# A change to a kernel

A Trainium2 kernel in Tile for eight cores. Each change is traced through the code before it is run; then its result is given, and at the end why.

## The inputs

From the reference program:

~~~python
D_MODEL = 2048
BATCH = 1
SEQ = 256
DEPTH = 2
N_META = 16
EPS = 1e-6
ATT_HEADS = 8
QK_NOPE = 128
QK_ROPE = 64
V_DIM = 128
Q_LORA = 512
KV_LORA = 256
ROPE_THETA = 10000.0
Q_BLOCK = 128
ATT_WIDTH = ATT_HEADS * V_DIM
SSM_GROUP = 16
SSM_WIDTH = D_MODEL - ATT_WIDTH
SSM_GROUPS = SSM_WIDTH // SSM_GROUP
SSM_STATE = 64
DT_MIN = 1e-3
DT_MAX = 1e-1
MIX_WIDTH = ATT_WIDTH + SSM_WIDTH
IN_COLS = Q_LORA + KV_LORA + QK_ROPE + SSM_WIDTH
D_FF = 5632
N_EXPERTS = 8
TOP_K = 2
D_FF_EXPERT = 1408
N_DENSE = (DEPTH + 1) // 2
N_MOE = DEPTH // 2
kernel_name = "hybrid_mla_s5_moe_encoder"
F32 = jnp.float32
~~~

The reference program's inputs, by name, type and shape, before any split over the cores:

~~~text
x: bfloat16 [1, 256, 2048]
meta_tokens: bfloat16 [16, 2048]
mix_norm: bfloat16 [2, 2048]
w_in: bfloat16 [2, 2048, 1856]
q_norm: bfloat16 [2, 512]
w_uq: bfloat16 [2, 512, 1536]
kv_norm: bfloat16 [2, 256]
w_ukv: bfloat16 [2, 256, 2048]
ssm_lambda_re: bfloat16 [2, 2, 64, 64]
ssm_lambda_im: bfloat16 [2, 2, 64, 64]
ssm_log_step: bfloat16 [2, 2, 64]
ssm_b_re: bfloat16 [2, 2, 64, 64, 16]
ssm_b_im: bfloat16 [2, 2, 64, 64, 16]
ssm_c_re: bfloat16 [2, 2, 64, 16, 64]
ssm_c_im: bfloat16 [2, 2, 64, 16, 64]
ssm_d: bfloat16 [2, 1024]
ssm_w_glu: bfloat16 [2, 1024, 1024]
attn_out_norm: bfloat16 [2, 1024]
ssm_out_norm: bfloat16 [2, 1024]
w_out: bfloat16 [2, 2048, 2048]
ffn_norm: bfloat16 [2, 2048]
dense_w_gate: bfloat16 [1, 2048, 5632]
dense_w_up: bfloat16 [1, 2048, 5632]
dense_w_down: bfloat16 [1, 5632, 2048]
moe_router: bfloat16 [1, 2048, 8]
moe_w_gate: bfloat16 [1, 8, 2048, 1408]
moe_w_up: bfloat16 [1, 8, 2048, 1408]
moe_w_down: bfloat16 [1, 8, 1408, 2048]
final_norm: bfloat16 [2048]
~~~

## The kernel

This version passes the check below. Parts that the changes do not touch are left out, as marked.

~~~python
import math
import numpy as np
from concourse import mybir
import concourse.bass as bass
F16 = mybir.dt.float16
BF = mybir.dt.bfloat16
F32 = mybir.dt.float32
U16 = mybir.dt.uint16
ALU = mybir.AluOpType
AF = mybir.ActivationFunctionType
AX = mybir.AxisListType
L = 272
META = 16
EPS = 1e-6
G8 = [list(range(8))]
R1, R2, R3, S, P = 0, 45056, 90112, 114688, 136960
MAGIC = 12582912.0
TWO_PI = 6.283185
def input_shard_spec():
    c8 = ("core_a", "core_b", "hbm")
    return {
        "w_uq": (None, None, c8),
# ... lines 23 to 43 left out
def _rope_consts():
    inv = 10000.0 ** (-np.arange(0, 64, 2, dtype=np.float64) / 64)
    ang = inv[:, None] * np.arange(L, dtype=np.float64)[None, :]
    c, s = np.cos(ang), np.sin(ang)
    cs = np.concatenate([c, c, s, s], 0)
    cd = np.concatenate([c, c, c, c], 0)
    sd = np.concatenate([s, s, s, s], 0)
    return cs, cd, sd
def kernel(tc, ins, outs):
    nc = tc.nc
    out = outs[0]
    V, A, PE, GP, SP = nc.vector, nc.scalar, nc.tensor, nc.gpsimd, nc.sync
# ... lines 56 to 62 left out
    NT = np.stack([nE, nE, nF, nF]).reshape(1, -1).repeat(128, 0)
    NM = np.stack([nE, nF]).reshape(1, -1).repeat(128, 0)
# ... lines 65 to 70 left out
    c4 = np.concatenate([(kk_[:, None] < kk_[None, :]).astype(np.float16), np.ones((128, 128), np.float16), np.tile(kk_[None, :].astype(np.float16), (128, 1))], 1)
# ... lines 72 to 75 left out
    rows = np.arange(832)
# ... lines 77 to 92 left out
    with tc.manual_schedule(engines={mybir.EngineType.SP, mybir.EngineType.PE, mybir.EngineType.DVE, mybir.EngineType.Activation, mybir.EngineType.Pool}), tc.sbuf_pool(name="main", bufs=1) as pool, tc.psum_pool(name="ps", bufs=8) as pp:
        cnt = [0]
        def T(off, shape, dt, name):
            cnt[0] += 1
            return pool.tile(list(shape), dt, offset=off, name=f"{name}_{cnt[0]}", tag=f"{name}_{cnt[0]}")
        def PS():
            cnt[0] += 1
            return pp.tile([128, 512], F32, name="ps", tag="ps")
        def mm(o, l, r, st, sp):
            PE.matmul(o, lhsT=l, rhs=r, start=st, stop=sp)
        def warm(n):
            if not n:
                return
            wps = PS()
            for _ in range(n):
                mm(wps[:, :], I16[:], I16[:].unsqueeze(1).to_broadcast([128, 4, 128]), True, True)
        def xchg(dst, src, repeat=None, rearrange=None):
            with tc.collective(replica_groups=G8, shared_outs=[dst], sems=1) as cc:
                (recv,) = cc.sems
                inc = cc.remote_dma_broadcast_einops(dst.bitcast(U16), src.bitcast(U16), remote_sem=recv, repeat=repeat, rearrange=rearrange)
                cc.wait_inc(recv, inc, acquire=[dst])
        class Multi:
            def __init__(self, dsts):
                self.cm = tc.collective(replica_groups=G8, shared_outs=dsts, sems=len(dsts))
                self.cc = self.cm.__enter__()
                self.sems = list(self.cc.sems)
            def send(self, dst, src, **kw):
                sem = self.sems.pop(0)
                inc = self.cc.remote_dma_broadcast_einops(dst.bitcast(U16), src.bitcast(U16), remote_sem=sem, **kw)
                self.cc.wait_inc(sem, inc, acquire=[dst])
                if not self.sems:
                    self.cm.__exit__(None, None, None)
        def xchgs(items):
            with tc.collective(replica_groups=G8, shared_outs=[d for d, *_ in items], sems=len(items)) as cc:
                incs = []
                for sem, (d, prep, kw) in zip(cc.sems, items):
                    srcap = prep()
                    incs.append(cc.remote_dma_broadcast_einops(d.bitcast(U16), srcap.bitcast(U16), remote_sem=sem, **kw))
                for sem, inc, (d, *_) in zip(cc.sems, incs, items):
                    cc.wait_inc(sem, inc, acquire=[d])
        gdump = nc.dram_tensor("gdump", [16, 4], F16, kind="Internal")
        gcnt = [0]
        def gate(t):
            g = gcnt[0]
            gcnt[0] += 1
            SP.dma_start(out=gdump[g:g + 1, 0:2], in_=t)
        pof = [P + 57184]
        def small(shape, dt, name):
            n = int(np.prod(shape[1:])) * (4 if dt == F32 else 2)
            t = T(pof[0], shape, dt, name)
            pof[0] += (n + 31) // 32 * 32
            assert pof[0] <= 196608 - 512
            return t
# ... lines 146 to 152 left out
        XS = R2 + 28672
# ... lines 154 to 162 left out
        A.dma_start(out=ldt[:], in_=ins["ssm_log_step"].rearrange("l d g -> (l d g)").unsqueeze(0).to_broadcast([128, 32]))
        A.dma_start(out=C2[:], in_=d_c2[:, :])
        A.dma_start(out=gb[:], in_=ins["mix_norm"][0].rearrange("(k p) -> k p", p=128))
        PH = C2[:, 0:4]
        NT4 = C2[:, 4:68].rearrange("p (tj d) -> p tj d", d=2)
        NM2 = C2[:, 68:100].rearrange("p (tj d) -> p tj d", d=2)
        RJ = C2[:, 100:135]
        SGN = C2[:, 135:136]
        HPI = C2[:, 136:137]
        MHALF = C2[:, 137:145]
        ident = C1[:, 0:128]
        CS = C1[:, 128:400]
        C3 = T(P + 1600, [128, 544], F32, "c3")
        COSD, SIND = C3[:, 0:272], C3[:, 272:544]
# ... lines 177 to 180 left out
        IBF = T(P + 4544, [128, 128], BF, "ibf")
# ... lines 182 to 186 left out
        H = T(P + 4800, [128, 2, L], F32, "h")
        smw = {}
        def load_win(l, part):
            w = smw.setdefault(l, {})
            if part == 0:
                w["win"] = T(S, [128, 16, 232], BF, "win")
            wi = ins["w_in"][l].rearrange("(k p) f -> p k f", p=128)
            for h in range(2):
                ks = slice(8 * h, 8 * h + 8)
                if part == 0:
                    SP.dma_start(out=w["win"][:, ks, 0:104], in_=wi[:, ks, bass.ds(pid * 104, 104)])
                else:
                    SP.dma_start(out=w["win"][:, ks, 104:232], in_=wi[:, ks, bass.ds(pid * 128 + 832, 128)])
# ... lines 200 to 212 left out
        def load_glu(l):
            w = smw[l]
            w["wglu"] = T(S + 15616, [128, 8, 128], BF, "wglu")
            SP.dma_start(out=w["wglu"][:], in_=ins["ssm_w_glu"][l].rearrange("(k p) f -> p k f", p=128))
            w["wout"] = T(S + 7424, [128, 16, 256], BF, "wout")
            for h in range(4):
                SP.dma_start(out=w["wout"][:, 4 * h:4 * h + 4, :], in_=ins["w_out"][l, 512 * h:512 * h + 512].rearrange("(k p) f -> p k f", p=128))
        rawb = T(P + 36832, [64, 2, 1024], BF, "rawb")
        rawc = T(R3 + 14848, [64, 16, 2, 64], BF, "rawc")
        def load_raw(i):
            nm = ("ssm_b_re", "ssm_b_im", "ssm_c_re", "ssm_c_im")[i]
            r = slice(32 * (i % 2), 32 * (i % 2) + 32)
            for dup in range(2):
                if i < 2:
                    SP.dma_start(out=rawb[r, dup, :], in_=ins[nm].rearrange("l d g a b -> (l d g) (a b)"))
                else:
                    SP.dma_start(out=rawc[r, :, dup, :], in_=ins[nm].rearrange("l d g a b -> (l d g) a b"))
        gsc = nc.dram_tensor("gsc", [2, 832], BF, kind="Internal")
# ... lines 231 to 242 left out
        def load_w0(k0, k1):
            for k in range(k0, k1):
                ksl = slice(128 * k, 128 * k + 128)
                SP.dma_start(out=W0[k // 8][:, k % 8, 0:704], in_=ins["dense_w_gate"][0, ksl, :])
                SP.dma_start(out=W0[k // 8][:, k % 8, 768:1408], in_=ins["dense_w_up"][0, ksl, 0:640])
        def load_w0_tail():
            for h in range(2):
                SP.dma_start(out=W0[h][:, :, 704:768], in_=ins["dense_w_up"][0, 1024 * h:1024 * h + 1024, 640:704].rearrange("(k p) f -> p k f", p=128))
        prm_b = small([128, 2, 8], BF, "prm_b")
        prm = small([128, 2, 8], F32, "prm")
# ... lines 253 to 256 left out
        def load_prm():
            for l in range(2):
                SP.dma_start(out=prm_b[0:104, l, 0:1], in_=gsc[l, bass.ds(pid * 104, 104)].unsqueeze(1))
        def load_prm2():
            for l in range(2):
                SP.dma_start(out=prm_b[:, l, 1:2], in_=ins["attn_out_norm"][l].unsqueeze(1))
                SP.dma_start(out=prm_b[:, l, 2:3], in_=ins["ssm_out_norm"][l].unsqueeze(1))
                SP.dma_start(out=prm_b[:, l, 3:5], in_=ins["ffn_norm"][l].rearrange("(k p) -> p k", p=128))
                SP.dma_start(out=prm_b[:, l, 5:7], in_=ins["mix_norm"][l, bass.ds(pid * 256, 256)].rearrange("(k p) -> p k", p=128))
                SP.dma_start(out=dtT[:, l, :], in_=ins["ssm_d"][l].rearrange("(g c) -> c g", c=16))
        onec = small([128, 4], BF, "onec")
# ... lines 268 to 280 left out
        def load_rest0():
            SP.dma_start(out=xo[0][0:16, :], in_=ins["meta_tokens"][:, bass.ds(pid * 256, 256)])
            SP.dma_start(out=xo[0][16:128, :], in_=ins["x"][0, 0:112, bass.ds(pid * 256, 256)])
            SP.dma_start(out=xo[1][:, :], in_=ins["x"][0, 112:240, bass.ds(pid * 256, 256)])
            SP.dma_start(out=xo[2][0:16, :], in_=ins["x"][0, 240:256, bass.ds(pid * 256, 256)])
            load_glu(0)
            SP.dma_start(out=wr[:], in_=ins["moe_router"][0, bass.ds(pid * 256, 256), :].rearrange("(k p) e -> p k e", p=128))
            SP.dma_start(out=e8[:], in_=d_e8[bass.ds(pid * 128, 128), :])
            load_prm2()
            load_w0(4, 16)
            load_w0_tail()
        lamT = small([128, 2, 32], F32, "lamT")
        RAW = T(R2 + 24576, [128, 4, 16, 32], F16, "RAW")
        dtv = small([128, 32], F32, "dtv")
        def ssm_lam():
            ps = PS()
            V.tensor_copy(lamt[:, :, 1, :], lamt[:, :, 0, :])
            for i in range(2):
                mm(ps[:, 32 * i:32 * i + 32], lamt[:, i].rearrange("r a b -> r (a b)"), IBF[0:32, 0:32], True, True)
            V.tensor_copy(lamT[:].rearrange("p a b -> p (a b)"), ps[:, 0:64])
            A.activation(out=dtv[:], in_=ldt[:], func=AF.Exp)
        def ssm_raw(i):
            for h in range(2):
                ps = PS()
                for c8 in range(8):
                    c = 8 * h + c8
                    if i == 0:
                        src = rawb[:].rearrange("r u (p c) -> r c (u p)", c=16)[:, c, :]
                    else:
                        src = rawc[:, c].rearrange("r u p -> r (u p)")
                    mm(ps[:, 64 * c8:64 * c8 + 64], src, IBF[0:64, 0:64], True, True)
                A.copy(RAW[:, 2 * i:2 * i + 2, 8 * h:8 * h + 8, :], ps[:].rearrange("p (c i r) -> p i c r", c=8, i=2))
        def build_ssm(l, B0, B):
            sl = slice(16 * l, 16 * l + 16)
            n = [0]
            def sm():
                n[0] += 64
                assert n[0] <= 1536
                return T(B0 + n[0] - 64, [128, 16], F32, "bs")
            def tt(o, a, b, op):
                V.tensor_tensor(out=o, in0=a, in1=b, op=op)
            def fl2(t):
                return t.rearrange("p a b -> p (a b)")
            ZA = B0 + 1536
# ... lines 325 to 329 left out
            def nfrac(o, a, t):
                V.tensor_scalar(out=t, in0=a, scalar1=MAGIC, scalar2=None, op0=ALU.add)
                V.scalar_tensor_tensor(out=o, in0=t, scalar=MAGIC, in1=a, op0=ALU.subtract, op1=ALU.subtract)
# ... lines 333 to 363 left out
            COS = T(P + 15776, [128, 16, 35], F32, "COS")
            SIN = T(P + 18016, [128, 16, 35], F32, "SIN")
# ... lines 366 to 379 left out
            SE = GP
            def st(o, a, b, op):
                SE.tensor_tensor(out=o, in0=a, in1=b, op=op)
# ... lines 383 to 396 left out
            def pterm(o, ta, xa):
                tt(o, tT[:, ta].unsqueeze(2).to_broadcast(sh), xa.unsqueeze(1).to_broadcast(sh), ALU.mult)
            EG = T(ZA, [128, 8, 16, 16], F16, "EG")
            tmpb = T(ZA + 4096, [128, 8, 16, 16], F16, "tmpb")
            ET = T(P + 22496, [128, 16, 128], F16, "ET") if l else T(R3 + 14848, [128, 16, 192], F16, "ET")
            Fm = T(P + 26592, [128, 8, 16, 16], F16, "Fm")
            F2 = T(P + 30688, [128, 128, 16], F16, "F2")
            M = T(P + 34784, [128, 8, 128], F16, "M")
# ... lines 405 to 444 left out
            KC = T(ZA, [128, 8, 240], F16, "KC")
# ... lines 446 to 481 left out
            yield
        def rs_tok(ms_src, n, name, eps=False):
            r = T(misc(n * 4), [128, n], F32, name)
            if eps:
                V.tensor_scalar(out=r[:], in0=ms_src, scalar1=EPS, scalar2=None, op0=ALU.add)
                ms_src = r[:]
            GP.tensor_tensor(out=r[:], in0=ms_src, in1=MHALF[:, 0:n], op=ALU.pow)
            return r
        mof = [0]
        def misc(nbytes):
            nb = (nbytes + 31) // 32 * 32
            if mof[0] + nb > 1024:
                mof[0] = 0
            o = P + 50688 + mof[0]
            mof[0] += nb
            return o
        def rows_of(dst, cols, tts, doff, scale=None):
            ps = PS()
            w = tts[-1][1] - tts[0][0]
            for j, (a, b) in enumerate(tts):
                a0 = a - tts[0][0]
                mm(ps[:, a0:a0 + b - a], cols[0:b - a, j:j + 1].to_broadcast([b - a, 128]), ident[0:b - a, 0:b - a], True, True)
            A.copy(dst, ps[:, 0:w])
            return ps
        def part_ss(sqs, col, tts, base):
            ps = PS()
            for j, (a, b) in enumerate(tts):
                for i, s in enumerate(sqs):
                    mm(ps[:, j:j + 1], s[:, a - base:a - base + 128], col, i == 0, i == len(sqs) - 1)
            return ps
        T0 = [(0, 128), (128, 256), (256, 272)]
# ... lines 513 to 516 left out
        B = {}
        bgen = build_ssm(0, R3, B)
        next(bgen)
        XT = T(P + 6976, [128, 16, L], BF, "xt0")
# ... lines 521 to 525 left out
        def xtr(k0, k1):
            for k in range(k0, k1):
                ps = PS()
                for j, (a, b) in enumerate(T0):
                    mm(ps[:, a:b], xt[j][0:b - a, 128 * k:128 * k + 128], IBF[0:b - a, 0:b - a], True, True)
                if k % 2 == 0:
                    V.tensor_copy(XT[:, k, :], ps[:, 0:L])
                else:
                    A.copy(XT[:, k, :], ps[:, 0:L])
# ... lines 535 to 539 left out
        def ssq(j):
            a, b = T0[j]
            if j == 2:
                A.activation(out=junk[:, 0:256], in_=xq[:], func=AF.Square, scale=2048.0 ** -0.5, accum_out=sq8[:])
                return
            A.activation(out=junk[0:b - a, :], in_=xt[j][0:b - a, :], func=AF.Square, scale=2048.0 ** -0.5, accum_out=ss0[0:b - a, j:j + 1])
        def wfold(h):
            ks = slice(8 * h, 8 * h + 8)
            gbc = lambda n: gm0[:, ks].unsqueeze(2).to_broadcast([128, 8, n])
            GP.tensor_tensor(out=wg32[:, ks], in0=win0[:, ks, 0:104], in1=gbc(104), op=ALU.mult)
            GP.tensor_copy(whi[:, ks], wg32[:, ks])
        def ufold(h):
            ks = slice(8 * h, 8 * h + 8)
            gbc = lambda n: gm0[:, ks].unsqueeze(2).to_broadcast([128, 8, n])
            GP.tensor_tensor(out=wu0[:, ks], in0=win0[:, ks, 104:232], in1=gbc(128), op=ALU.mult)
        def wfold2(h):
            ks = slice(8 * h, 8 * h + 8)
            V.tensor_tensor(out=wlo[:, ks], in0=wg32[:, ks], in1=whi[:, ks], op=ALU.subtract)
        ssq(0)
        ssq(1)
        ssq(2)
        V.tensor_reduce(out=sel8[:], in_=ident.rearrange("p (t c) -> p t c", c=8), axis=AX.X, op=ALU.add)
        ps = PS()
        mm(ps[:, 0:16], gb[:], IBF[0:16, 0:16], True, True)
# ... lines 564 to 569 left out
        ps = PS()
        mm(ps[0:16, 0:1], sel8[:], sq8[:], True, True)
        V.tensor_copy(ss0[0:16, 2:3], ps[0:16, 0:1])
        warm(4)
        rh0t = rs_tok(ss0[:], 3, "rh0", True)
        wfold2(0)
        wfold2(1)
        ufold(0)
        ufold(1)
        def prep0():
            V.tensor_copy(mkb[0:104, :], mkf[0:104, :])
            V.tensor_copy(prm[:, :, 0:1], prm_b[:, :, 0:1])
        def own_h():
            for m in range(2):
                ps = PS()
                for j, (a, b) in enumerate(T0):
                    mm(ps[:, a:b], xo[j][0:b - a, 128 * m:128 * m + 128], IBF[0:b - a, 0:b - a], True, True)
                A.copy(H[:, m, :], ps[:, 0:L])
        def send_A(l, gcol, q0, tts, hsq):
            w = L - q0
            n3 = len(tts)
            mA = T(P + 56064, [128, 2 * w + 2 * n3], F16, "mA")
            if n3 == 3:
                GP.memset(hsq[:, :, L:384], 0.0)
            for g in range(2):
                V.tensor_scalar(out=mA[:, g * w:(g + 1) * w], in0=H[:, g, q0:L], scalar1=prm[:, l, gcol + g:gcol + g + 1], scalar2=None, op0=ALU.mult)
            for g in range(2):
                A.activation(out=hsq[:, g, 0:w], in_=H[:, g, q0:L], func=AF.Square)
            ps = part_ss([hsq[:, 0], hsq[:, 1]], onec[:, 0:1], tts, q0)
            mv = mA[:, 2 * w:].bitcast(F32)
            V.tensor_scalar(out=mv, in0=ps[:, 0:n3], scalar1=EPS / 8, scalar2=None, op0=ALU.add)
            XG = T(P + 6976, [128, 8, 2 * w + 2 * n3], F16, "XG")
            xchg(XG[:], mA[:], repeat="R p f -> S p R f")
            warm(10)
            ms = T(misc(12), [128, n3], F32, "msA")
            V.tensor_reduce(out=ms[:], in_=XG[:, :, 2 * w:].bitcast(F32).rearrange("p r c -> p c r"), axis=AX.X, op=ALU.add)
            r = rs_tok(ms[:], n3, "rA")
            return XG, r
        def mixer(l, get_x, rh, B, TA, W, loads, hooks):
            hk = lambda nm: hooks.get(nm, lambda: None)()
            q0 = 0 if l == 0 else META
            nq = L - q0
            tq = T0 if l == 0 else T1
            n3 = len(tq)
            XO = P + 6976
            nh = 1 if l else 2
            CW = nh * L
            psc, psu = PS(), PS()
            cws = [lambda k: W["win"][:, k, 0:104]] if l else [lambda k: whi[:, k, :], lambda k: wlo[:, k, :]]
            uw = (lambda k: W["win"][:, k, 104:232]) if l else (lambda k: wu0[:, k, :])
            Rh = T(TA + 22272, [128, L], F32, "Rh")
            for k in range(16):
                mm(psc[0:104, 0:L], cws[0](k), get_x(k), k == 0, l == 1 and k == 15)
            rows_of(Rh[:], rh(), T0, TA + 19104)
            hk("rows")
            for cw in cws[1:]:
                for k in range(16):
                    mm(psc[0:104, 0:L], cw(k), get_x(k), False, k == 15)
            for k in range(8):
                mm(psu[:, 0:L], uw(k), get_x(k), k == 0, False)
            sq = T(TA + 14208, [128, 384], BF, "sqc")
            GP.memset(sq[:, L:], 0.0)
            if l:
                mC = T(P + 51712, [128, CW + 12], F16, "mC")
                GP.memset(mC[:], 0.0)
            else:
                mC = mC0
            c32 = T(TA + 13120, [128, L], F32, "c32")
            V.tensor_tensor(out=c32[0:104, :], in0=psc[0:104, 0:L], in1=Rh[0:104, :], op=ALU.mult)
            A.activation(out=sq[0:104, 0:L], in_=c32[0:104, :], func=AF.Square)
            if l:
                V.tensor_scalar(out=mC[0:104, 0:L], in0=c32[0:104, :], scalar1=prm[0:104, l, 0:1], scalar2=None, op0=ALU.mult)
            else:
                cg = T(TA + 20640, [128, L], F32, "cg")
                V.tensor_scalar(out=cg[0:104, :], in0=c32[0:104, :], scalar1=prm[0:104, l, 0:1], scalar2=None, op0=ALU.mult)
                V.tensor_copy(mC[0:104, 0:L], cg[0:104, :])
                V.tensor_tensor(out=mC[0:104, L:2 * L], in0=cg[0:104, :], in1=mC[0:104, 0:L], op=ALU.subtract)
            ps = PS()
            for j, (a, b) in enumerate(T0):
                mm(ps[:, j:j + 1], sq[0:104, a:a + 128], mkb[0:104, 1:2], True, True)
            for j, (a, b) in enumerate(tq):
                mm(ps[:, 3 + j:4 + j], sq[0:104, a:a + 128], mkb[0:104, 0:1], True, True)
            mv = mC[:, CW:].bitcast(F32)
            V.tensor_scalar(out=mv[:, 0:3 + n3], in0=ps[:, 0:3 + n3], scalar1=EPS / 8, scalar2=None, op0=ALU.add)
            CG = T(P + 36832, [128, 8, L + 12], F16, "CG") if l else T(R2 + 28672, [128, 8, CW + 12], F16, "CG")
            xchg(CG[:], mC[:], repeat="R p f -> S p R f")
            loads(0, CG[0:1, 0, 0:2])
            for k in range(8, 16):
                mm(psu[:, 0:L], uw(k), get_x(k), False, k == 15)
            hk("postC")
            def ssm():
                u16 = T(TA, [128, L], F16, "u16")
                V.tensor_tensor(out=u16[:], in0=psu[:, 0:L], in1=Rh[:], op=ALU.mult)
                ut = T(TA + 544, [34, 8, 8, 16], F16, "ut")
                for hf in range(2):
                    ps = PS()
                    for t in range(4):
                        mm(ps[0:34, 128 * t:128 * t + 128], u16[:, 4 * hf + t::8], I16[:], True, True)
                    dst = ut[:, :, 4 * hf:4 * hf + 4, :].rearrange("k g t c -> k t g c")
                    srcp = ps[0:34, :].rearrange("k (t g c) -> k t g c", t=4, g=8)
                    if hf == 0:
                        V.tensor_copy(dst, srcp)
                    else:
                        A.copy(dst, srcp)
                U = T(TA + 2592, [128, 8, 34], F16, "U")
                ps = PS()
# ... lines 676 to 682 left out
                Hs = T(TA + 10912, [128, 16, 35], F16, "Hs")
                fl = lambda t: t.rearrange("p a b -> p (a b)")
                GP.memset(v[:, :, 0:1], 0.0)
                for d in range(2):
# ... lines 687 to 709 left out
                for hf in range(2):
                    ps = PS()
                    for j in range(4):
                        g = 4 * hf + j
                        o = ps[0:34, 128 * j:128 * j + 128]
                        for d in range(2):
                            mm(o, Hc[:, 8 * d + g, 0:34], B["F"][:, :, 8 * d + g], d == 0, False)
                            mm(o, Hs[:, 8 * d + g, 0:34], B["F2"][:, :, 8 * d + g], False, False)
                        mm(o, U[:, g, :], B["M"][:, g, :], False, True)
                    dst = ysb[:, :, 4 * hf:4 * hf + 4, :].rearrange("k t g c -> k g t c")
                    srcp = ps[0:34, :].rearrange("k (g t c) -> k g t c", t=8, g=4)
                    if hf == 0:
                        V.tensor_copy(dst, srcp)
                    else:
                        A.copy(dst, srcp)
                psy = PS()
                for t in range(8):
                    mm(psy[:, t:L:8], ysb[:, t].rearrange("k g c -> k (g c)"), I16[0:34, 0:34], True, True)
                y = psy[:, q0:L]
                w1 = T(TA + 3136, [128, nq], F32, "w1")
                w2 = T(TA + 4224, [128, nq], F32, "w2")
                g2 = T(TA + 12032, [128, nq], F32, "g2")
                A.activation(out=w1[:], in_=y, func=AF.Square)
                V.tensor_scalar(out=w1[:], in0=w1[:], scalar1=0.044715, scalar2=1.0, op0=ALU.mult, op1=ALU.add)
                V.tensor_tensor(out=w1[:], in0=w1[:], in1=y, op=ALU.mult)
                A.activation(out=w2[:], in_=w1[:], func=AF.Tanh, scale=math.sqrt(2.0 / math.pi))
                mG = T(P + 52288, [128, nq], F16, "mG")
                V.scalar_tensor_tensor(out=mG[:], in0=w2[:], scalar=1.0, in1=y, op0=ALU.add, op1=ALU.mult)
                V.scalar_tensor_tensor(out=g2[:], in0=w2[:], scalar=1.0, in1=y, op0=ALU.add, op1=ALU.mult)
                GG = T(P + 41376, [128, 8, nq], F16, "GG")
                OG = T(S if l else P + 36832, [128, 8, nq + 2 * n3], F16, "OG")
                SG = T(P + 45728, [128, 8, nq + 2 * n3], F16, "SG")
                mx_ = Multi([GG[:], OG[:], SG[:]])
                mxs.append((mx_, OG, SG))
                mx_.send(GG[:], mG[:], repeat="R p f -> S p R f")
                loads(1, GG[0:1, 0, 0:2])
                yield (g2, GG)
            def att():
                V.tensor_scalar(out=W["wq"][:, :, 192:224], in0=W["wq"][:, :, 160:192], scalar1=-1.0, scalar2=None, op0=ALU.mult)
                V.tensor_copy(W["wq"][:, :, 224:256], W["wq"][:, :, 128:160])
                if l == 0:
                    V.tensor_copy(selb[:], self_[:])
                msc = T(misc(24), [128, 3 + n3], F32, "msc")
                V.tensor_reduce(out=msc[:], in_=CG[:, :, CW:CW + 6 + 2 * n3].bitcast(F32).rearrange("p r c -> p c r"), axis=AX.X, op=ALU.add)
                rc = rs_tok(msc[:], 3 + n3, "rc")
                rkv = rc[:, 0:3]
                yield
                Rk = T(TA + 15840, [128, L], F32, "Rk")
                rows_of(Rk[:], rkv, T0, TA + 19104)
                yield
                qn = T(XO, [128, nq], F32, "qn")
# ... lines 761 to 764 left out
                for h in range(nh):
                    hs = slice(h * L, h * L + L)
                    for s in range(4):
                        mm(psk[:, 0:L], W["wkv"][:, s, 0:128], CG[:, 4 + s, hs], s + h == 0, s == 3 and h == nh - 1)
                    mm(pa[:, 0:L], selb[:, 0:128], CG[:, 7, hs], h == 0, h == nh - 1)
                    mm(pb[:, 0:L], selb[:, 128:256], CG[:, 7, hs], h == 0, h == nh - 1)
# ... lines 771 to 796 left out
                PT = T(XO + 6752, [128, 3, nq], F16, "PT")
# ... lines 798 to 868 left out
            if l:
                OG = next(ga)
# ... lines 871 to 873 left out
            if not l:
                OG = next(ga)
            def glu():
# ... lines 877 to 882 left out
                if n3 == 3:
                    GP.memset(sq3[:, nq:], 0.0)
                A.activation(out=sq3[:, 0:nq], in_=g2[:], func=AF.Square, scale=0.25)
                V.tensor_scalar(out=mS[:, 0:nq], in0=g2[:], scalar1=prm[:, l, 2:3], scalar2=0.25, op0=ALU.mult, op1=ALU.mult)
                ps = part_ss([sq3[:]], onec[:, 1:2], tq, q0)
                mv = mS[:, nq:].bitcast(F32)
                V.tensor_scalar(out=mv, in0=ps[:, 0:n3], scalar1=EPS / 8, scalar2=None, op0=ALU.add)
                mx_, OG, SG = mxs[0]
                mx_.send(SG[:], mS[:], repeat="R p f -> S p R f")
                return SG
            SG = glu()
            def omm(pw, buf, kb0, m):
                for k in range(8):
                    mm(pw[m][:, 0:nq], W["wout"][:, kb0 + k, 128 * m:128 * m + 128], buf[:, k, 0:nq], k == 0, k == 7)
            def oadd(pw, R, m):
                t = T(TA + 3136 + 1088 * m, [128, nq], F32, "wo")
                V.tensor_tensor(out=t[:], in0=pw[m][:, 0:nq], in1=R[:], op=ALU.mult)
                V.tensor_tensor(out=H[:, m, q0:L], in0=H[:, m, q0:L], in1=t[:], op=ALU.add)
            po, pz = [PS(), PS()], [PS(), PS()]
            def orow_r(buf):
                ms = T(misc(12), [128, n3], F32, "ms")
                V.tensor_reduce(out=ms[:], in_=buf[:, :, nq:].bitcast(F32).rearrange("p r c -> p c r"), axis=AX.X, op=ALU.add)
                return rs_tok(ms[:], n3, "rs")
            def orow_R(r, ro):
                R = T(ro, [128, nq], F32, "R")
                rows_of(R[:], r[:], tq, TA + 19104)
                return R
            rO = orow_r(OG)
            omm(po, OG, 0, 0)
            omm(po, OG, 0, 1)
            RO = orow_R(rO, TA + 16928)
            rS = orow_r(SG)
            omm(pz, SG, 8, 0)
            RS = orow_R(rS, TA + 18016)
            oadd(po, RO, 0)
            oadd(po, RO, 1)
            omm(pz, SG, 8, 1)
            oadd(pz, RS, 0)
            oadd(pz, RS, 1)
        def glu_hid(pg, pu, R, R05, n, hid_out, i, base, rows=128):
            a = T(base, [128, n], F32, "ga")
            b = T(base + 1088, [128, n], F32, "gb")
            t = T(base + 2176 + 1088 * (i % 2), [128, n], F32, "gt")
            V.tensor_tensor(out=a[0:rows], in0=pg, in1=R[0:rows], op=ALU.mult)
            V.tensor_tensor(out=b[0:rows], in0=pu, in1=R05[0:rows], op=ALU.mult)
            A.activation(out=t[0:rows], in_=a[0:rows], func=AF.Tanh, scale=0.5)
            V.scalar_tensor_tensor(out=t[0:rows], in0=t[0:rows], scalar=1.0, in1=a[0:rows], op0=ALU.add, op1=ALU.mult)
            V.tensor_tensor(out=hid_out, in0=t[0:rows], in1=b[0:rows], op=ALU.mult)
        def loads0(step, t):
            if step == 0:
                gate(t)
                load_rest0()
        def rows0():
            prep0()
            next(bgen)
            next(bgen)
        def postC0():
            ssm_raw(0)
        def postU0():
            ssm_raw(1)
            next(bgen)
            next(bgen)
        def nx():
            next(bgen)
        def nxx():
            next(bgen)
            next(bgen)
        def nx2():
            next(bgen)
            next(bgen)
            warm(4)
            next(bgen)
        def att1():
            for _ in bgen:
                pass
            A.activation(out=sq8[:], in_=sq8[:], func=AF.Exp)
            V.tensor_copy(prm[:, :, 1:8], prm_b[:, :, 1:8])
            own_h()
        mixer(0, lambda k: XT[:, k, :], lambda: rh0t[:], B, R2, smw[0], loads0, {"rows": rows0, "postC": postC0, "postU": postU0, "att0": nx2, "att0b": nx, "rot": nxx, "att1b": nx, "att1": att1})
        hsq = T(R2 + 5312, [128, 2, 384], BF, "hsq")
        XG, rA = send_A(0, 3, 0, T0, hsq)
        gate(XG[0:1, 0, 0:2])
        DD = T(R3, [128, 6, 2048], BF, "DD")
        for k in range(6):
            n = 128 if k < 5 else 64
            if n == 64:
                GP.memset(DD[64:128, k, :], 0.0)
            SP.dma_start(out=DD[0:n, k, :], in_=ins["dense_w_down"][0, 128 * k:128 * k + n, :])
# ... lines 971 to 974 left out
        MG = [T(R2 + 22528 * i, [128, 8, 1408], BF, "MG") for i in range(2)]
        MU = [T(R1 + 22528 * i, [128, 8, 1408], BF, "MU") for i in range(2)]
        def load_moe(t, nm, k0, k1):
            for k in range(k0, k1):
                SP.dma_start(out=t[k // 8][:, k % 8, :], in_=ins[nm][0, 0, 128 * k:128 * k + 128, :])
        B1 = {}
        bgen = build_ssm(1, R2 + 28672, B1)
        RF = T(P + 49024, [128, L], F32, "RF")
        load_moe(MG, "moe_w_gate", 0, 8)
        hid = T(P + 45728, [128, 6, L], F16, "hid0")
        GP.memset(hid[64:128, 5, :], 0.0)
        wsel = lambda k: (W0[k // 8], k % 8)
        xk = lambda k: XG[:, k // 2, (k % 2) * L:(k % 2 + 1) * L]
        for f in range(5):
            pg, pu = PS(), PS()
            for o, w in ((pg, 0), (pu, 768)):
                for k in range(16):
                    t, kk = wsel(k)
                    mm(o[:, 0:L], t[:, kk, w + 128 * f:w + 128 * f + 128], xk(k), k == 0, k == 15)
                if f == 0 and w == 0:
                    rows_of(RF[:], rA[:], T0, P + 36832)
                    for _ in range(3):
                        next(bgen)
            glu_hid(pg[:, 0:L], pu[:, 0:L], RF, RF, L, hid[:, f, :], f, P + 51712)
            next(bgen)
            if f == 1:
                next(bgen)
        pg = PS()
        for k in range(16):
            t, kk = wsel(k)
            mm(pg[:, 0:L], t[:, kk, 640:768], xk(k), k == 0, k == 15)
        glu_hid(pg[0:64, 0:L], pg[64:128, 0:L], RF, RF, L, hid[0:64, 5, :], 5, P + 51712, rows=64)
        src = [T(P + 6976 + 4352 * g, [128, 8, L], F16, "a2s") for g in range(2)]
        dst = [T(P + 36832 + 4352 * g, [128, 8, L], F16, "a2d") for g in range(2)]
        for m in [2 * i for i in range(8)] + [2 * i + 1 for i in range(8)]:
            ps = PS()
            for k in range(6):
                mm(ps[:, 0:L], DD[:, k, 128 * m:128 * m + 128], hid[:, k, :], k == 0, k == 5)
            if (m // 2) % 2 == 0:
                V.tensor_scalar(out=src[m % 2][:, m // 2, :], in0=ps[:, 0:L], scalar1=0.5, scalar2=None, op0=ALU.mult)
            else:
                A.activation(out=src[m % 2][:, m // 2, :], in_=ps[:, 0:L], func=AF.Copy, scale=0.5)
            if m == 2:
                for _ in bgen:
                    pass
                load_moe(MG, "moe_w_gate", 8, 12)
            if m >= 14:
                xchg(dst[m % 2][:], src[m % 2][:], rearrange="R p S f -> S p R f")
        for m in range(2):
            ps = PS()
            for r in range(8):
                mm(ps[:, 0:L], I16[:], dst[m][:, r, :], r == 0, r == 7)
            V.tensor_tensor(out=H[:, m, :], in0=H[:, m, :], in1=ps[:, 0:L], op=ALU.add)
        NQ = 256
        hsq = T(R3 + 5312, [128, 2, 384], BF, "hsq")
        XG1, rA1 = send_A(1, 5, 0, T0, hsq)
        gate(XG1[0:1, 0, 0:2])
        load_moe(MG, "moe_w_gate", 12, 16)
        def loads1(step, t):
            gate(t)
            if step == 0:
                load_moe(MU, "moe_w_up", 0, 16)
        mixer(1, lambda k: XG1[:, k // 2, (k % 2) * L:(k % 2 + 1) * L], lambda: rA1[:], B1, R3, smw[1], loads1, {})
        MD1 = T(R3, [128, 6, 2048], BF, "MD1")
        MD2 = T(S, [128, 5, 2048], BF, "MD2")
        C4 = T(P + 1600, [128, 384], F16, "c4")
        SP.dma_start(out=C4[:], in_=d_c4[:, :])
        TRI, ON16, IOTA = C4[:, 0:128], C4[:, 128:256], C4[:, 256:384]
        V.tensor_tensor(out=wrg[:], in0=wr[:], in1=prm[:, 1, 3:5].unsqueeze(2).to_broadcast([128, 2, 8]), op=ALU.mult)
        hg = T(P + 56064, [128, 2, NQ], F16, "hg")
        for g in range(2):
            V.tensor_scalar(out=hg[:, g, :], in0=H[:, g, META:L], scalar1=prm[:, 1, 3 + g:4 + g], scalar2=None, op0=ALU.mult)
        hsq = T(R3 + 23360, [128, 2, NQ], BF, "hsq")
        for g in range(2):
            A.activation(out=hsq[:, g, :], in_=H[:, g, META:L], func=AF.Square)
        pst, psl = [PS(), PS()], PS()
        for j in range(2):
            for g in range(2):
                mm(psl[:, 9 * j:9 * j + 8], H[:, g, META + 128 * j:META + 128 * j + 128], wrg[:, g, :], g == 0, g == 1)
        for j in range(2):
            for g in range(2):
                mm(pst[j][:, 128 * g:128 * g + 128], hg[:, g, 128 * j:128 * j + 128], I16[:], True, True)
            for g in range(2):
                mm(psl[:, 9 * j + 8:9 * j + 9], hsq[:, g, 128 * j:128 * j + 128], onec[:, 0:1], g == 0, g == 1)
        mL = T(P + 52736, [128, 36], F16, "mL")
        V.tensor_copy(mL[:].bitcast(F32), psl[:, 0:18])
        XL = T(P + 52832, [128, 8, 36], F16, "XL")
# ... lines 1062 to 1065 left out
        def prep_x():
            A.copy(mT[:, 0:256], pst[0][:, 0:256])
            V.tensor_copy(mT[:, 256:512], pst[1][:, 0:256])
            return mT[:]
        def prep_r():
            V.tensor_copy(rsrc[:].rearrange("p s g t -> p g s t"), H[:, :, META:L].rearrange("p g (s t) -> p g s t", s=8))
            return rsrc[:]
# ... lines 1073 to 1084 left out
        QS = T(P + 54912, [128, 128], F32, "QS")
        GP.tensor_tensor(out=qs1[:], in0=ident[:, 0:32], in1=ident[:, 32:64], op=ALU.add)
        GP.tensor_tensor(out=qs1[:], in0=qs1[:], in1=ident[:, 64:96], op=ALU.add)
        GP.tensor_tensor(out=qs1[:], in0=qs1[:], in1=ident[:, 96:128], op=ALU.add)
        GP.tensor_copy(QS[:].rearrange("p (q t) -> p q t", q=4), qs1[:].unsqueeze(1).to_broadcast([128, 4, 32]))
        qo = [P + 27392]
        def Q(shape, dt, name):
            n = int(np.prod(shape[1:])) * (2 if dt in (F16, BF) else 4)
            t = T(qo[0], shape, dt, name)
            qo[0] += (n + 31) // 32 * 32
            assert qo[0] <= P + 28640
            return t
        lgm = Q([128, 2, 9], F32, "lgm")
        V.tensor_reduce(out=lgm[:].rearrange("p j c -> p (j c)"), in_=XL[:].bitcast(F32).rearrange("p r c -> p c r"), axis=AX.X, op=ALU.add)
# ... lines 1099 to 1102 left out
        V.tensor_tensor(out=lo8[:], in0=lgm[:, :, 0:8], in1=e8[:].unsqueeze(1).to_broadcast([128, 2, 8]), op=ALU.mult)
        lo = Q([128, 2], F32, "lo")
        V.tensor_reduce(out=lo[:], in_=lo8[:], axis=AX.X, op=ALU.add)
        mask = Q([128, 2], F32, "mask")
        V.tensor_tensor(out=mask[:], in0=lo[:], in1=m8[:, :, 1], op=ALU.is_ge)
# ... lines 1108 to 1117 left out
        V.tensor_tensor(out=mr[:], in0=mask[:], in1=rr[:], op=ALU.mult)
        pos = Q([128, 4], F32, "pos")
        V.tensor_copy(pos[:, 0:3], psp[:, 0:3])
        ST = T(P + 19872, [128, 2, 128], F16, "ST")
        SG_ = T(P + 20896, [128, 2, 128], F16, "SGt")
        S2 = T(P + 20384, [128, 2, 128], F16, "S2")
        XA = T(P + 45728, [128, 16, 128], F16, "XA")
        hid = T(P + 24576, [128, 11, 128], F16, "hid1")
        Y = T(P + 15776, [128, 2048], F16, "Y")
        src = T(P + 28640, [128, 8, 16, 32], F16, "a2s")
        dst = T(P + 36832, [128, 8, 16, 32], F16, "a2d")
# ... lines 1129 to 1133 left out
        V.tensor_tensor(out=ga[:, :, 0], in0=m8[:, :, 1], in1=m8[:, :, 0], op=ALU.subtract)
        V.tensor_tensor(out=ga[:, :, 1], in0=lo[:], in1=m8[:, :, 0], op=ALU.subtract)
        V.tensor_tensor(out=ga[:], in0=ga[:], in1=rr[:].unsqueeze(2).to_broadcast([128, 2, 2]), op=ALU.mult)
        A.activation(out=ga[:], in_=ga[:], func=AF.Exp)
        go = Q([128, 2], F32, "go")
        V.tensor_scalar(out=go[:], in0=ga[:, :, 0], scalar1=2.0, scalar2=2.0, op0=ALU.mult, op1=ALU.add)
        V.reciprocal(out=go[:], in_=go[:])
        V.tensor_tensor(out=go[:], in0=go[:], in1=ga[:, :, 1], op=ALU.mult)
        V.tensor_tensor(out=go[:], in0=go[:], in1=mask[:], op=ALU.mult)
        def moe_gather():
            for q in range(4):
                ps = PS()
                for i in range(4):
                    k = 4 * q + i
                    for j in range(2):
                        mm(ps[:, 128 * i:128 * i + 128], XT2[:, k // 2, 256 * j + 128 * (k % 2):256 * j + 128 * (k % 2) + 128], ST[:, j, :], j == 0, j == 1)
                o = XA[:, 4 * q:4 * q + 4, :].rearrange("p a b -> p (a b)")
                if q % 2 == 0:
                    V.tensor_copy(o, ps[:])
                else:
                    A.copy(o, ps[:])
        def moe_s2():
            for j in range(2):
                V.tensor_scalar(out=SG_[:, j, :], in0=IOTA, scalar1=pos[:, j:j + 1], scalar2=go[:, j:j + 1], op0=ALU.is_equal, op1=ALU.mult)
            ps = PS()
            for j in range(2):
                mm(ps[:, 128 * j:128 * j + 128], SG_[:, j, :], I16[:], True, True)
            A.copy(S2[:].rearrange("p j t -> p (j t)"), ps[:, 0:256])
# ... lines 1162 to 1174 left out
            def scatter(q):
                for m in range(4 * q, 4 * q + 4):
                    ps = PS()
                    mm(ps[:, 0:256], Y[:, 128 * m:128 * m + 128], S2[:].rearrange("p j t -> p (j t)"), True, True)
                    o = src[:, :, 4 * (m % 4) + m // 4, :]
                    i_ = ps[:, 0:256].rearrange("p (s t) -> p s t", s=8)
                    if not first:
                        V.tensor_tensor(out=o, in0=o, in1=i_, op=ALU.add)
                    elif m % 2 == 0:
                        V.tensor_copy(o, i_)
                    else:
                        A.copy(o, i_)
# ... lines 1187 to 1225 left out
        V.tensor_scalar(out=msf[:], in0=psn[:, 0:1], scalar1=EPS, scalar2=None, op0=ALU.add)
        rf = rs_tok(msf[:], 1, "rf")
        ov = out[0].rearrange("(r t) (q f) -> q t r f", r=8, q=4)
        FG = [T(P + 6976 + 4096 * h, [128, 8, 256], BF, "FG") for h in range(2)]
        mF = [T(P + 19072 + 512 * h, [128, 256], BF, "mF") for h in range(2)]
        def prep_f(h):
            V.scalar_tensor_tensor(out=mF[h][:], in0=pso[h][:, 0:256], scalar=rf[:, 0:1], in1=gft[:, 256 * h:256 * h + 256], op0=ALU.mult, op1=ALU.mult)
            return mF[h][:]
# ... lines 1234 to 1238 left out
~~~

## The check

Each version is built for the chip and then run in the instruction-level simulator with its race detector on. The run must end, and the outputs must be finite and agree with the reference within bounds. A version can fail by a data race, a semaphore race, a deadlock, NaN or inf, wrong values, a read of memory that it has not written, or a refusal by the build. The simulator fills memory that was never written with NaN and refuses most reads of bytes that still belong to an earlier tile. Tile gives a tile its slot at its first write; tiles of one tag take their slots in the order in which the code first writes them, while other ready work may be reordered; a deadlock over slots is found when the kernel is built.

## Change 1, to the kernel above

~~~diff
--- before.py
+++ after.py
@@ -585,26 +585,26 @@
                 for j, (a, b) in enumerate(T0):
                     mm(ps[:, a:b], xo[j][0:b - a, 128 * m:128 * m + 128], IBF[0:b - a, 0:b - a], True, True)
                 A.copy(H[:, m, :], ps[:, 0:L])
-        def send_A(l, gcol, q0, tts, hsq):
-            w = L - q0
-            n3 = len(tts)
-            mA = T(P + 56064, [128, 2 * w + 2 * n3], F16, "mA")
-            if n3 == 3:
-                GP.memset(hsq[:, :, L:384], 0.0)
+        def send_A(l, gcol, hsq, pre, mx, XGs, fill):
+            mA = [T(P + 56064 + 544 * g, [128, L + 6 * g], F16, "mA") for g in range(2)]
+            GP.memset(hsq[:, :, L:384], 0.0)
             for g in range(2):
-                V.tensor_scalar(out=mA[:, g * w:(g + 1) * w], in0=H[:, g, q0:L], scalar1=prm[:, l, gcol + g:gcol + g + 1], scalar2=None, op0=ALU.mult)
-            for g in range(2):
-                A.activation(out=hsq[:, g, 0:w], in_=H[:, g, q0:L], func=AF.Square)
-            ps = part_ss([hsq[:, 0], hsq[:, 1]], onec[:, 0:1], tts, q0)
-            mv = mA[:, 2 * w:].bitcast(F32)
-            V.tensor_scalar(out=mv, in0=ps[:, 0:n3], scalar1=EPS / 8, scalar2=None, op0=ALU.add)
-            XG = T(P + 6976, [128, 8, 2 * w + 2 * n3], F16, "XG")
-            xchg(XG[:], mA[:], repeat="R p f -> S p R f")
-            warm(10)
-            ms = T(misc(12), [128, n3], F32, "msA")
-            V.tensor_reduce(out=ms[:], in_=XG[:, :, 2 * w:].bitcast(F32).rearrange("p r c -> p c r"), axis=AX.X, op=ALU.add)
-            r = rs_tok(ms[:], n3, "rA")
-            return XG, r
+                pre(g)
+                V.tensor_scalar(out=mA[g][:, 0:L], in0=H[:, g, :], scalar1=prm[:, l, gcol + g:gcol + g + 1], scalar2=None, op0=ALU.mult)
+                A.activation(out=hsq[:, g, 0:L], in_=H[:, g, :], func=AF.Square)
+                if g == 0:
+                    mx.send(XGs[0][:], mA[0][:], repeat="R p f -> S p R f")
+            ps = part_ss([hsq[:, 0], hsq[:, 1]], onec[:, 0:1], T0, 0)
+            V.tensor_scalar(out=mA[1][:, L:].bitcast(F32), in0=ps[:, 0:3], scalar1=EPS / 8, scalar2=None, op0=ALU.add)
+            mx.send(XGs[1][:], mA[1][:], repeat="R p f -> S p R f")
+            warm(fill)
+        def recv_A(XGs):
+            ms = T(misc(12), [128, 3], F32, "msA")
+            V.tensor_reduce(out=ms[:], in_=XGs[1][:, :, L:].bitcast(F32).rearrange("p r c -> p c r"), axis=AX.X, op=ALU.add)
+            return rs_tok(ms[:], 3, "rA")
+        def a_tiles():
+            return [T(P + 6976 + 4352 * g, [128, 8, L + 6 * g], F16, "XG") for g in range(2)]
+        KE = [2 * i for i in range(8)] + [2 * i + 1 for i in range(8)]
         def mixer(l, get_x, rh, B, TA, W, loads, hooks):
             hk = lambda nm: hooks.get(nm, lambda: None)()
             q0 = 0 if l == 0 else META
@@ -618,14 +618,18 @@
             cws = [lambda k: W["win"][:, k, 0:104]] if l else [lambda k: whi[:, k, :], lambda k: wlo[:, k, :]]
             uw = (lambda k: W["win"][:, k, 104:232]) if l else (lambda k: wu0[:, k, :])
             Rh = T(TA + 22272, [128, L], F32, "Rh")
-            for k in range(16):
-                mm(psc[0:104, 0:L], cws[0](k), get_x(k), k == 0, l == 1 and k == 15)
+            KO = KE if l else list(range(16))
+            for i, k in enumerate(KO):
+                if l and i == 8:
+                    for i_, k_ in enumerate(KO[:8]):
+                        mm(psu[:, 0:L], uw(k_), get_x(k_), i_ == 0, False)
+                mm(psc[0:104, 0:L], cws[0](k), get_x(k), i == 0, l == 1 and i == 15)
             rows_of(Rh[:], rh(), T0, TA + 19104)
             hk("rows")
             for cw in cws[1:]:
                 for k in range(16):
                     mm(psc[0:104, 0:L], cw(k), get_x(k), False, k == 15)
-            for k in range(8):
+            for k in range(0 if l else 8):
                 mm(psu[:, 0:L], uw(k), get_x(k), k == 0, False)
             sq = T(TA + 14208, [128, 384], BF, "sqc")
             GP.memset(sq[:, L:], 0.0)
@@ -654,7 +658,7 @@
             CG = T(P + 36832, [128, 8, L + 12], F16, "CG") if l else T(R2 + 28672, [128, 8, CW + 12], F16, "CG")
             xchg(CG[:], mC[:], repeat="R p f -> S p R f")
             loads(0, CG[0:1, 0, 0:2])
-            for k in range(8, 16):
+            for k in KO[8:]:
                 mm(psu[:, 0:L], uw(k), get_x(k), False, k == 15)
             hk("postC")
             def ssm():
@@ -730,9 +734,8 @@
                 w2 = T(TA + 4224, [128, nq], F32, "w2")
                 g2 = T(TA + 12032, [128, nq], F32, "g2")
                 A.activation(out=w1[:], in_=y, func=AF.Square)
-                V.tensor_scalar(out=w1[:], in0=w1[:], scalar1=0.044715, scalar2=1.0, op0=ALU.mult, op1=ALU.add)
-                V.tensor_tensor(out=w1[:], in0=w1[:], in1=y, op=ALU.mult)
-                A.activation(out=w2[:], in_=w1[:], func=AF.Tanh, scale=math.sqrt(2.0 / math.pi))
+                V.scalar_tensor_tensor(out=w1[:], in0=w1[:], scalar=1.0 / 0.044715, in1=y, op0=ALU.add, op1=ALU.mult)
+                A.activation(out=w2[:], in_=w1[:], func=AF.Tanh, scale=0.044715 * math.sqrt(2.0 / math.pi))
                 mG = T(P + 52288, [128, nq], F16, "mG")
                 V.scalar_tensor_tensor(out=mG[:], in0=w2[:], scalar=1.0, in1=y, op0=ALU.add, op1=ALU.mult)
                 V.scalar_tensor_tensor(out=g2[:], in0=w2[:], scalar=1.0, in1=y, op0=ALU.add, op1=ALU.mult)
@@ -917,8 +920,7 @@
             oadd(po, RO, 0)
             oadd(po, RO, 1)
             omm(pz, SG, 8, 1)
-            oadd(pz, RS, 0)
-            oadd(pz, RS, 1)
+            return lambda m: oadd(pz, RS, m)
         def glu_hid(pg, pu, R, R05, n, hid_out, i, base, rows=128):
             a = T(base, [128, n], F32, "ga")
             b = T(base + 1088, [128, n], F32, "gb")
@@ -958,10 +960,12 @@
             A.activation(out=sq8[:], in_=sq8[:], func=AF.Exp)
             V.tensor_copy(prm[:, :, 1:8], prm_b[:, :, 1:8])
             own_h()
-        mixer(0, lambda k: XT[:, k, :], lambda: rh0t[:], B, R2, smw[0], loads0, {"rows": rows0, "postC": postC0, "postU": postU0, "att0": nx2, "att0b": nx, "rot": nxx, "att1b": nx, "att1": att1})
+        fin = mixer(0, lambda k: XT[:, k, :], lambda: rh0t[:], B, R2, smw[0], loads0, {"rows": rows0, "postC": postC0, "postU": postU0, "att0": nx2, "att0b": nx, "rot": nxx, "att1b": nx, "att1": att1})
         hsq = T(R2 + 5312, [128, 2, 384], BF, "hsq")
-        XG, rA = send_A(0, 3, 0, T0, hsq)
-        gate(XG[0:1, 0, 0:2])
+        XG = a_tiles()
+        send_A(0, 3, hsq, fin, Multi([t[:] for t in XG]), XG, 5)
+        rA = recv_A(XG)
+        gate(XG[1][0:1, 0, 0:2])
         DD = T(R3, [128, 6, 2048], BF, "DD")
         for k in range(6):
             n = 128 if k < 5 else 64
@@ -984,27 +988,29 @@
         hid = T(P + 45728, [128, 6, L], F16, "hid0")
         GP.memset(hid[64:128, 5, :], 0.0)
         wsel = lambda k: (W0[k // 8], k % 8)
-        xk = lambda k: XG[:, k // 2, (k % 2) * L:(k % 2 + 1) * L]
+        xk = lambda k: XG[k % 2][:, k // 2, 0:L]
         for f in range(5):
             pg, pu = PS(), PS()
-            for o, w in ((pg, 0), (pu, 768)):
-                for k in range(16):
+            for o, w, ks in ((pg, 0, KE[:8]), (pu, 768, KE[:8]), (pg, 0, KE[8:]), (pu, 768, KE[8:])) if f == 0 else ((pg, 0, KE), (pu, 768, KE)):
+                for k in ks:
                     t, kk = wsel(k)
                     mm(o[:, 0:L], t[:, kk, w + 128 * f:w + 128 * f + 128], xk(k), k == 0, k == 15)
-                if f == 0 and w == 0:
+                if f == 0 and w == 0 and ks[-1] == 15:
                     rows_of(RF[:], rA[:], T0, P + 36832)
                     for _ in range(3):
                         next(bgen)
+                elif f and w == 0:
+                    next(bgen)
+                    if f == 1:
+                        next(bgen)
             glu_hid(pg[:, 0:L], pu[:, 0:L], RF, RF, L, hid[:, f, :], f, P + 51712)
-            next(bgen)
-            if f == 1:
-                next(bgen)
         pg = PS()
         for k in range(16):
             t, kk = wsel(k)
             mm(pg[:, 0:L], t[:, kk, 640:768], xk(k), k == 0, k == 15)
         glu_hid(pg[0:64, 0:L], pg[64:128, 0:L], RF, RF, L, hid[0:64, 5, :], 5, P + 51712, rows=64)
-        src = [T(P + 6976 + 4352 * g, [128, 8, L], F16, "a2s") for g in range(2)]
+        XG1 = a_tiles()
+        src = [T(o, [128, 8, L], F16, "a2s") for o in (P + 15776, R1)]
         dst = [T(P + 36832 + 4352 * g, [128, 8, L], F16, "a2d") for g in range(2)]
         for m in [2 * i for i in range(8)] + [2 * i + 1 for i in range(8)]:
             ps = PS()
@@ -1014,27 +1020,34 @@
                 V.tensor_scalar(out=src[m % 2][:, m // 2, :], in0=ps[:, 0:L], scalar1=0.5, scalar2=None, op0=ALU.mult)
             else:
                 A.activation(out=src[m % 2][:, m // 2, :], in_=ps[:, 0:L], func=AF.Copy, scale=0.5)
-            if m == 2:
+            if m == 0:
+                next(bgen)
+            if m == 8:
                 for _ in bgen:
                     pass
                 load_moe(MG, "moe_w_gate", 8, 12)
+            if m == 14:
+                mx1 = Multi([dst[0][:], dst[1][:], XG1[0][:], XG1[1][:]])
             if m >= 14:
-                xchg(dst[m % 2][:], src[m % 2][:], rearrange="R p S f -> S p R f")
-        for m in range(2):
+                mx1.send(dst[m % 2][:], src[m % 2][:], rearrange="R p S f -> S p R f")
+        def sum_dst(m):
             ps = PS()
             for r in range(8):
                 mm(ps[:, 0:L], I16[:], dst[m][:, r, :], r == 0, r == 7)
             V.tensor_tensor(out=H[:, m, :], in0=H[:, m, :], in1=ps[:, 0:L], op=ALU.add)
         NQ = 256
         hsq = T(R3 + 5312, [128, 2, 384], BF, "hsq")
-        XG1, rA1 = send_A(1, 5, 0, T0, hsq)
-        gate(XG1[0:1, 0, 0:2])
+        send_A(1, 5, hsq, sum_dst, mx1, XG1, 3)
+        rA1 = recv_A(XG1)
+        gate(XG1[1][0:1, 0, 0:2])
         load_moe(MG, "moe_w_gate", 12, 16)
         def loads1(step, t):
             gate(t)
             if step == 0:
                 load_moe(MU, "moe_w_up", 0, 16)
-        mixer(1, lambda k: XG1[:, k // 2, (k % 2) * L:(k % 2 + 1) * L], lambda: rA1[:], B1, R3, smw[1], loads1, {})
+        fin = mixer(1, lambda k: XG1[k % 2][:, k // 2, 0:L], lambda: rA1[:], B1, R3, smw[1], loads1, {})
+        fin(0)
+        fin(1)
         MD1 = T(R3, [128, 6, 2048], BF, "MD1")
         MD2 = T(S, [128, 5, 2048], BF, "MD2")
         C4 = T(P + 1600, [128, 384], F16, "c4")
~~~

### Trace

1. Hunks, in order.
- `send_A` is split. It now uses two `mA` tiles (P+56064 and P+56608), two sends on a `Multi`, a `pre(g)` call, `recv_A`, `a_tiles` (P+6976 and P+11328) and `KE`.
- `mixer`: the k order becomes `KO`, and for l=1 the first eight `psu` matmuls move inside the `psc` loop.
- The tail of the `psu` loop follows `KO[8:]`.
- The GELU argument is refactored.
- `mixer` returns `lambda m: oadd(pz, RS, m)`.
- Layer 0 uses `fin`, a two-semaphore `Multi` and `gate(XG[1]...)`.
- Dense FFN: f=0 runs in halves, and the `next(bgen)` calls move.
- `src` moves to P+15776 and R1, and XG1 is named earlier.
- The end of `bgen` moves from m==2 to m==8. `mx1` has four semaphores, `sum_dst` becomes `pre`, and `fin(0)`, `fin(1)` follow mixer 1.

2. `mA` sizes. Tile 0 holds 272*2 = 544 bytes, P+56064 to P+56608. Tile 1 holds 278*2 = 556 bytes, ending at P+57164, below the `small` area at P+57184. XG tile 0 has 8*272*2 = 4352 bytes, to P+11328; tile 1 has 8*278*2 = 4448, to P+15776 exactly. The fp32 view of `mA[1][:, L:]` starts at byte 544, a multiple of 4, and holds 3 values. These fit.

3. Are the accumulation flags right under `KE`? `KE` is 0,2,...,14,1,...,15. For l=1, `psc` starts at i=0 and stops at i=15. At i=8 the `psu` group starts with k=0 and covers the evens; `KO[8:]` runs 1,3,...,15 and stops at k==15. `psc` and `psu` are separate `PS()` tiles, one bank each, so one start flag does not clear the other's written bits; the Trainium skill's PSUM page confines that clearing to the bank containing the output. For l=0, `KO` is 0..15, `range(8)` runs as before, and `KO[8:]` is 8..15. Closed.

4. GELU. Old argument: c*(0.044715*y²+1)*y. New: (y²+1/0.044715)*y, then scale 0.044715*c. These are algebraically equal. `y` is the only PSUM input of the `scalar_tensor_tensor`; `w1` is SBUF. Legal and equal.

5. `fin` for layer 0. `pre(0)` adds pz[0]*RS into H[:,0], then the scaled copy and the square read H[:,0], and the send follows. `pre(1)` does the same for g=1. Both halves of `hsq` precede `part_ss`, and columns 272..383 are memset. `pz` keeps two banks until `fin`, with one further tile for `part_ss` and one for `warm`: four of eight. For layer 1, `fin(0)` and `fin(1)` run before `hg` reads H. Nothing is lost.

6. Semaphore counts. The layer 0 `Multi` has two semaphores and two sends. `mx1` has four: dst at m=14 and m=15, then XG1[0] and XG1[1] in `send_A`. Its exit comes on the fourth, and no collective opens in between. XG1 reuses the bytes of XG, whose last matmul readers precede m=0. `sum_dst(0)` needs dst[0] only. The counts match.

7. f=0 in halves. The list is (pg, evens), (pu, evens), (pg, odds), (pu, odds). `ks[-1]` is 14, 14, 15, 15, so `rows_of` and three `next` run once, before `glu_hid` reads `RF`. Each group has one start (k=0) and one stop (k=15), in its own bank. Fine.

8. New `src` addresses. src[1] at R1 takes 4352 bytes of W0, whose last reads are the sixth `pg`; MU is loaded there later, in `loads1`. src[0] covers P+15776 to P+20128. `build_ssm` has `COS = T(P + 15776, [128, 16, 35], F32` to P+18016 and `SIN = T(P + 18016, ...)` to P+20256. So src[0] covers all of COS and 2112 of SIN's 2240 bytes. Formerly src spanned P+6976 to P+15680 and missed both.

9. Are COS and SIN dead by m=0? Count of `next(bgen)` for layer 1: f=0 gives 3, f=1 gives 2, f=2, 3 and 4 give 1 each, total 8. Then m=0 writes src[0] before the ninth `next`; the generator is exhausted only at m==8. So the build is unfinished when src[0] is first written, and src[0] stays live until the send at m=14.

10. Who reads COS and SIN later? The reading lines are left out (366-379, 687-709). Their shape decides most of it: 35 columns come from `RJ = C2[:, 100:135]`, and axis 16 is 8*d+g. `ssm` has `Hs = T(TA + 10912, [128, 16, 35]`, consumed as `Hc[:, 8 * d + g, 0:34]` and `Hs[...]` with 34 chunks of 8 tokens. The t tables of the build use `NT4` and `NM2` instead. COS and SIN are thus the per-chunk rotations of the scan, needed in `mixer(1, ...)`, after m=14. The printed layout agrees: attention tiles such as `PT` (XO+6752) stop below P+15776, and the region from there to M's end at P+36832 is kept for the tables; `Y` takes P+15776 only in the MoE.

11. Consequence. If COS was first written before m=0, src[0]'s first write needs bytes whose tile still has readers in mixer 1. The schedule is manual, so those readers come later in program order. They depend on XG1, which follows the dst exchange, which follows src. The slot for src[0] waits for a release behind it: a cycle over slots, found at build. If COS were first written after m=0, it would wait for src[0], released only after the m=14 send, while program order places its build at m==8 or before; that too is a cycle.

12. Weighing. Steps 2 to 7 close. The overlap of src[0] with COS and SIN is certain in address and, by shape, in lifetime; the unseen reads are the only reserve. Lacking slot enforcement, the same overlap would appear as a refused read or wrong scan values. The forecast is a deadlock over slots at build.

Verdict before the run: it deadlocks (chance of passing: 12 in 100).

### Result

The version deadlocked.

~~~text
concourse.bass_interp.DeadlockException: Deadlock detected!
Tile a2s_323_1566 (needed by I-1577, InstTensorScalarPtr from kernel.py::1020) is waiting for a slot of tag 'a2s_323' (without tag= or offset=, a tile's tag is its name) of pool 'main' (bufs=1); live tiles on the bytes of that tag's free slots: COS_273_1285, SIN_274_1286.
If tiles on the same bytes must be live at the same time, give one of them other bytes, for example with offset= or a larger ring window.
Core 0, ins I-1579, InstTensorTensor from kernel.py::321 deadlocked waiting for instruction I-1577, InstTensorScalarPtr from kernel.py::1020 to start in instruction I-1579
Core 0, ins I-1580, InstTensorTensor from kernel.py::321 deadlocked waiting for instruction I-1579, InstTensorTensor from kernel.py::321 to complete in instruction I-1580
Core 0, ins I-1596, InstTensorScalarPtr from kernel.py::1020 deadlocked waiting for instruction I-1580, InstTensorTensor from kernel.py::321 to start in instruction I-1596
Core 0, ins I-1604, InstActivation from kernel.py::1022 deadlocked waiting for instruction I-1588, InstActivation from kernel.py::1022 to start in instruction I-1604
Core 0, ins I-1612, InstTensorScalarPtr from kernel.py::1020 deadlocked waiting for instruction I-1596, InstTensorScalarPtr from kernel.py::1020 to start in instruction I-1612
Core 0, ins I-1620, InstMatmult from kernel.py::458 deadlocked waiting for instruction I-1580, InstTensorTensor from kernel.py::321 to complete in instruction I-1620
Core 0, ins I-1621, InstMatmult from kernel.py::459 deadlocked waiting for instruction I-1580, InstTensorTensor from kernel.py::321 to complete in instruction I-1621
Core 0, ins I-1621, InstMatmult from kernel.py::459 deadlocked waiting for instruction I-1620, InstMatmult from kernel.py::458 to start in instruction I-1621
Core 0, ins I-1622, InstMatmult from kernel.py::458 deadlocked waiting for instruction I-1580, InstTensorTensor from kernel.py::321 to complete in instruction I-1622
[cut]
~~~

## Trying a fix

Steps 8, 9 and 11 found this: src[0], a2s_323_1566, waits at I-1577 on COS_273_1285 and SIN_274_1286, and the build's I-1579 waits behind it. src[0] needs bytes clear of COS, SIN and XG1; R1 + 4352, beside src[1], lies in finished W0, likely 22528 bytes per half.

~~~diff
--- before.py
+++ after.py
@@ -1011,5 +1011,5 @@
         glu_hid(pg[0:64, 0:L], pg[64:128, 0:L], RF, RF, L, hid[0:64, 5, :], 5, P + 51712, rows=64)
         XG1 = a_tiles()
-        src = [T(o, [128, 8, L], F16, "a2s") for o in (P + 15776, R1)]
+        src = [T(o, [128, 8, L], F16, "a2s") for o in (R1 + 4352, R1)]
         dst = [T(P + 36832 + 4352 * g, [128, 8, L], F16, "a2d") for g in range(2)]
         for m in [2 * i for i in range(8)] + [2 * i + 1 for i in range(8)]:
~~~

src[0] then covers bytes 4352 to 8704, next to src[1] at 0 to 4352. It needs only W0's last matmuls, which precede m == 0, and MU is first written after the exchanges. COS and SIN may stay live through mixer 1. W0's declaration is left out, so its address rests on the layout. A fault in the four-semaphore Multi or the later build steps could have been hidden behind this one, but both appear consistent in count and space. Chance of passing: 84 in 100.

The patched version passed the check.

The run confirms that the deadlock is gone with src[0] at R1 + 4352; the patched version was not run on a chip. The patch cures the fault: the buffer no longer shares bytes with COS and SIN. No order is added and no part of the change is given up. That W0 holds those bytes rests on left-out lines. How long COS and SIN stay live is not shown.

## Why change 1 failed

The deciding rule, from the build's message, is that a tile gets no slot while another tile is live on its bytes. Here the wait could not end, because the remaining work on Vector, which the manual schedule keeps in order, stands behind the blocked write. The message does not name the reader of COS and SIN that is still to come. Before the change the two `src` buffers took bytes of `XG` below P+15776, whose matmul readers had all been issued before m=0, so the first write waited for no later instruction.

On a chip. The build stops while the instructions are being ordered, so no program exists and nothing reaches a chip.

The trace in hindsight. The forecast was right. Step 8 found the overlap and steps 9 and 11 the cycle.

Steps 9 and 10 rested in part on left-out lines. The unfinished build of step 9 is confirmed, since a build instruction waits behind the blocked write. Step 10 took the later readers from the shapes of the scan; that they stand in `mixer(1, ...)` remains a guess, because the message shows only that COS and SIN are live. The second case of step 11, COS first written after m=0, is excluded by that line. The patched version passed, so no second fault was hidden.

To carry over. When a buffer moves to a new fixed offset, compare its byte range with every tile on those bytes, and see which readers of those tiles come after its first write. Where a generator builds the tiles, count the steps run before that write. A reader still to come means a deadlock only if it must itself wait for that write; otherwise the write just waits for it.
